# A change to a kernel

A Trainium2 kernel in raw Bass. Each change is traced through the code before it is run; then its result is given, and at the end why.

## The inputs

From the reference program:

~~~python
D_MODEL = 1024
BATCH = 1
SEQ = 256
DEPTH = 2
D_RNN = D_MODEL
N_LRU_BLOCKS = 8
LRU_BLOCK = D_RNN // N_LRU_BLOCKS
CONV_WIDTH = 4
CONV_PAD_LEFT = 1
LRU_C = 8.0
HEAD_DIM = 64
HEADS_PER_GROUP = 4
WINDOWS = (128, 512, 2048)
DILATIONS = (1, 4, 16)
N_GROUPS = len(WINDOWS)
N_ATT_HEADS = N_GROUPS * HEADS_PER_GROUP
ATT_WIDTH = N_ATT_HEADS * HEAD_DIM
ATT_OUT = HEADS_PER_GROUP * HEAD_DIM
ROT_DIM = HEAD_DIM // 4
ROPE_THETA = 500000.0
BAND_BLOCK = 64
N_BRANCHES = 2
IN_WIDTH = 2 * D_RNN + 3 * ATT_WIDTH + N_BRANCHES * D_MODEL
D_FF = 2816
N_EXPERTS = 8
TOP_K = 2
D_EXPERT = 3584
N_DENSE = (DEPTH + 1) // 2
N_MOE = DEPTH // 2
RMS_EPS = 1e-6
kernel_name = "hybrid_rglru_dilated_attn_moe_encoder"
_drawn_inputs = setup_inputs
def setup_inputs(seed: int = 0) -> dict:
    key = jax.random.key(seed)
    ks = jax.random.split(key, 24)
    f32 = jnp.float32
    def nrm(k, shape, fan_in):
        return jax.random.normal(k, shape, f32) * (fan_in ** -0.5)
    u = jax.random.uniform(ks[10], (DEPTH, 2, D_RNN), f32, 0.9, 0.999)
    a0 = u ** (1.0 / LRU_C)
    lru_lambda = jnp.log(a0) - jnp.log1p(-a0)
    return {
        "x": jax.random.normal(ks[0], (BATCH, SEQ, D_MODEL), f32),
        "norm_mix_g": 1.0 + 0.02 * jax.random.normal(ks[1], (DEPTH, D_MODEL), f32),
        "w_in": nrm(ks[2], (DEPTH, D_MODEL, IN_WIDTH), D_MODEL),
        "conv_w": nrm(ks[3], (DEPTH, CONV_WIDTH, D_RNN), CONV_WIDTH),
        "conv_b": 0.02 * jax.random.normal(ks[4], (DEPTH, D_RNN), f32),
        "w_rgate": nrm(ks[5], (DEPTH, 2, N_LRU_BLOCKS, LRU_BLOCK, LRU_BLOCK), LRU_BLOCK),
        "b_rgate": 0.02 * jax.random.normal(ks[6], (DEPTH, 2, D_RNN), f32),
        "w_igate": nrm(ks[7], (DEPTH, 2, N_LRU_BLOCKS, LRU_BLOCK, LRU_BLOCK), LRU_BLOCK),
        "b_igate": 0.02 * jax.random.normal(ks[8], (DEPTH, 2, D_RNN), f32),
        "lru_lambda": lru_lambda,
        "w_proj_lru": nrm(ks[11], (DEPTH, D_RNN, D_MODEL), D_RNN),
        "w_proj_att": nrm(ks[12], (DEPTH, ATT_OUT, D_MODEL), ATT_OUT),
        "w_out": nrm(ks[13], (DEPTH, D_MODEL, D_MODEL), D_MODEL),
        "norm_ffn_g": 1.0 + 0.02 * jax.random.normal(ks[14], (DEPTH, D_MODEL), f32),
        "w_dense_gate": nrm(ks[15], (N_DENSE, D_MODEL, D_FF), D_MODEL),
        "w_dense_up": nrm(ks[16], (N_DENSE, D_MODEL, D_FF), D_MODEL),
        "w_dense_down": nrm(ks[17], (N_DENSE, D_FF, D_MODEL), D_FF),
        "w_router": nrm(ks[18], (N_MOE, D_MODEL, N_EXPERTS), D_MODEL),
        "w_exp_gate": nrm(ks[19], (N_MOE, N_EXPERTS, D_MODEL, D_EXPERT), D_MODEL),
        "w_exp_up": nrm(ks[20], (N_MOE, N_EXPERTS, D_MODEL, D_EXPERT), D_MODEL),
        "w_exp_down": nrm(ks[21], (N_MOE, N_EXPERTS, D_EXPERT, D_MODEL), D_EXPERT),
        "final_norm_g": 1.0 + 0.02 * jax.random.normal(ks[22], (D_MODEL,), f32),
    }
def setup_inputs(seed=0):
    import zlib
    import numpy as np
    out = dict(_drawn_inputs(seed))
    spreads = {}
    factors = {'b_rgate': 3.326, 'b_igate': 2.945, 'final_norm_g': 2.824}
    for name, (base, spread) in spreads.items():
        noise = np.random.default_rng([zlib.crc32(name.encode()), seed]).standard_normal(out[name].shape)
        drawn = base * np.exp(spread * noise) if base else spread * noise
        out[name] = __import__('jax').numpy.asarray(drawn.astype(out[name].dtype))
    for name, factor in factors.items():
        out[name] = (out[name] * factor).astype(out[name].dtype)
    return out
~~~

## The kernel

This version passes the check below. Parts that the changes do not touch are left out, as marked.

~~~python
from collections import deque
from contextlib import ExitStack
import numpy as np
import concourse.bass as bass
from concourse import mybir
F32 = mybir.dt.float32
F32R = mybir.dt.float32r
I32 = mybir.dt.int32
ALU = mybir.AluOpType
ACT = mybir.ActivationFunctionType
AX = mybir.AxisListType
P = 128
D = 1024
KT = D // P
T = 256
TB = T // P
DEPTH = 2
CB = 512
HEADS, SLOTS, GROUPS, DH = 12, 4, 3, 64
QK = 2 * HEADS * DH
VW = HEADS * DH
WINDOWS, DILATIONS = (128, 512, 2048), (1, 4, 16)
UNITS = TB * SLOTS
PAIRS = UNITS // 2
KEYS = T + 2 * P
RES = 4
F_DENSE, F_EXP, EXPERTS = 2816, 3584, 8
EPS = 1e-6
SCALE = DH ** -0.5
NEG = -1e30
PART = 2048
HALF = PART // 2
R = 6
H = 4
LAG = 3
MIXER = ([(("x", n), "n", i) for i in range(2) for n in range(2)]
# ... lines 37 to 41 left out
DSTEPS = F_DENSE // CB
STRIP = 32
GROUPS_E = 3
CAP = STRIP * GROUPS_E
LANES = P // STRIP
UNITS_E = 2
LANE_W = F_EXP // (UNITS_E * LANES)
UNIT_W = LANES * LANE_W
UNIT_TILES = LANE_W // STRIP
UNIT_PARTS = 2 * KT
def dense_order():
    out = []
    for c in range(DSTEPS + 1):
        kind, parts = ("n", 2) if c < DSTEPS else ("h", 1)
        step = [((w, c), kind, i) for w in ("gate", "up") for i in range(parts)]
        out += sorted(step, key=lambda part: part[2]) if c == 0 else step
        if c:
            out += [(("down", c - 1, n), "n", 0) for n in range(2)]
    return out[:-1] + [(("down", DSTEPS, 0), "s", 0)] + out[-1:]
def expert_order():
    out = [("in", u, kt + k, m) for u in range(UNITS_E) for kt in range(0, KT, 2) for m in range(2) for k in range(2)]
    return out + [("down", d) for d in range(UNITS_E * UNIT_TILES // 2)]
E_ORDER = expert_order()
E_PARTS = len(E_ORDER)
N_IN = E_ORDER.index(("down", 0))
N_DOWN = E_PARTS - N_IN
AT_COMBINE = [2, 2, 4, 4]
WHOLE = N_DOWN // 4 * 4
HID_TURNS = TB * (P // STRIP) ** 2
PUT_OFF = 3
E_TURNS = 4
TURNED_G = GROUPS_E * (P // STRIP)
SLOW = 2
SETS = 4
ROW_ACT = 12
ROW_DVE = 5
BY_GROUP = (2, 0, 1)
def schedule():
    steps = []
    def norm_half(k, n):
        steps.extend([("xg", k, n), ("sq", k, n)])
# ... lines 83 to 87 left out
        def at(gap, *what):
            side.setdefault(gap, []).extend(what)
# ... lines 90 to 155 left out
            def turns(name, half):
                c = name[1] - 1
                if c < 0 or c == DSTEPS - 1 or name[0] == "down":
                    at_ = None
                else:
                    at_ = half + 4 * (name[0] == "up")
                out = [("tt", L, c, g) for g in {0: (0, 1), 1: (2,), 2: (3,), 3: (4, 5), 4: (6,), 5: (7,)}.get(at_, ())]
                return out + [("tc", L, c)] * (at_ == 5)
# ... lines 164 to 184 left out
STEPS = schedule()
# ... lines 186 to 218 left out
HALF_AT, LAST_HALF, PAIR, FREED, KIND, TURN, N_TURN, N_HALF, HIGHS = tables()
STATIC_PARTS = N_HALF // 2
assert E_PARTS % SLOW == 0 and LANE_W % STRIP == 0 and UNIT_W <= PART
WIDE = R + H
def wide_ring():
    loads = [(STATIC_PARTS + R - 1 - i) // R for i in range(R)] + [0] * (WIDE - R)
    place, value = [], []
    for m in range(EXPERTS * E_PARTS):
        p = (STATIC_PARTS + m) % R if m < R else m if m < WIDE else place[m - WIDE]
        loads[p] += 1
        place.append(p)
        value.append(16 * loads[p])
    return place, value, loads
PLACE, LANDED_AT, LOADS = wide_ring()
C_ID, C_IOTA, C_BEFORE, C_ONES = 0, P, 2 * P, 3 * P
C_MASK = 4 * P
C_COS = C_MASK + TB * KEYS
C_SIN = C_COS + TB * 8
C_LOW = C_SIN + TB * 8
C_END = C_LOW + EXPERTS * EXPERTS
V_CONVW = 0
V_CONVB = V_CONVW + DEPTH * 4 * KT
V_BR = V_CONVB + DEPTH * KT
V_BI = V_BR + DEPTH * 2 * KT
V_LAM = V_BI + DEPTH * 2 * KT
V_ROUTER = V_LAM + DEPTH * 2 * KT
V_END = V_ROUTER + KT * EXPERTS
def build(nc, stream, e_in, e_down, gates_w, x_in, norms, consts_in, vecs_in, out, tokens, table):
    with ExitStack() as ctx:
        def keep(name, shape, dt=F32, into=ctx):
            return into.enter_context(nc.sbuf_tensor(name, shape, dt))
        def sem(name):
            return ctx.enter_context(nc.semaphore(name))
# ... lines 252 to 262 left out
        xn = keep("xn", [P, TB, D])
        gain = keep("gain", [P, D])
        const = keep("const", [P, C_END])
        vec = keep("vec", [P, V_END])
        NC = DEPTH * 2 * KT
# ... lines 268 to 344 left out
        bank = [ctx.enter_context(nc.psum_tensor(f"bank{i}", [P, CB], F32)) for i in range(4)]
        mid = ctx.enter_context(nc.psum_tensor("mid", [P, 2, CB], F32))
        turn = [ctx.enter_context(nc.psum_tensor(f"turn{i}", [P, CB], F32)) for i in range(2)]
        sT = xn[:, :, :].rearrange("p b d -> p (b d)")[:, 0:4 * N_DOWN * STRIP].rearrange(
            "p (s d t) -> p s d t", s=4, d=N_DOWN)
        early = [bank[0][:, :], bank[1][:, :], bank[2][:, :]]
        late = [bank[3][:, :], mid[:, 0, :], mid[:, 1, :]]
        def acc(p, b):
            return mid[:, b, :] if p == 2 else bank[2 * p + b][:, :]
# ... lines 354 to 356 left out
        before = const[:, C_BEFORE:C_BEFORE + P]
# ... lines 358 to 368 left out
        ms, sd, rstd = (small[:, 2 * i:2 * i + 2] for i in range(3))
# ... lines 370 to 398 left out
        rstd_ready = sem("inverse_deviation_ready")
# ... lines 400 to 451 left out
        g_full = sem("gather_full")
        g_ready = sem("gathered")
# ... lines 454 to 457 left out
        summed = sem("output_added")
        row_act = sem("output_rows_scalar_steps")
        row_dve = sem("output_rows_vector_steps")
        row_blank = sem("output_rows_blank")
        row_stored = sem("output_rows_stored")
        pick_s = sem("pick_steps")
        pick_ready = sem("picks_ready")
        pick_landed = [sem(f"pick_landed{i}") for i in range(2 * TB)]
        picked_added = sem("picked_added")
        zeroed = sem("zeroed")
        out_sem = sem("out_landed")
        final_sum = sem("final_squares_summed")
        idle_s = sem("root_table_fetched")
        done = sem("final_ready")
        def product_done(eng, key):
            eng.wait_ge(used, LAST_HALF[key])
        def bank_full(eng, idx):
            eng.wait_ge(turned, idx + 1)
        def bank_read(eng, idx):
            eng.wait_ge(turn_free[idx % 2], idx // 2 + 1)
        def split_hi(act, h):
            part = h // 2
            if h == 0:
                act.wait_ge(first_landed, 16)
            elif h % 2 == 0 or h == 1:
                act.wait_ge(landed[part % R], 16 * (part // R + 1))
            if h >= H:
                act.wait_ge(used, h - H + 1)
            lo = (h % 2) * HALF
            n = CB if h == 0 else HALF
            nc.scalar.activation(w_hi[:, h % H, 0:n], raw[:, part % R, lo:lo + n],
                                 ACT.Copy).then_inc(hi_ready, 1)
        def split_lo(dve, h):
            part = h // 2
            lo = (h % 2) * HALF
            dve.wait_ge(hi_ready, h + 1)
            nc.vector.tensor_tensor(w_lo[:, h % H, :], raw[:, part % R, lo:lo + HALF],
                                    w_hi[:, h % H, :].bitcast(F32), ALU.subtract).then_inc(lo_ready, 1)
        def half_of(key, part):
            return HALF_AT[key, part]
        def scans_done(L, d, hf):
            return (L * 2 + d) * KT + 4 * (hf + 1)
        def evac_value(key, n=0):
            return FREED[key][n] + TB
        def evacuated(eng, key, n=0):
            eng.wait_ge(pair_free[PAIR[key][n]], evac_value(key, n))
        def mid_before(L, use):
            lru = min(use, 8)
            at_ = use - lru
            return L * (8 + PAIRS) + use, L * (8 * 4 + UNITS) + 4 * lru + 2 * at_
        def by_residue(a):
            return a.rearrange("p n (j r) -> p n r j", r=RES)
        def xslice(n):
            return slice(n * CB, (n + 1) * CB)
        gain_row, ones_row = qk[0:1, 0, 0:D], qk[0:1, 1, 0:P]
        def x_done(eng, k, n, b):
            L = (k - 1) // 2
            if k == 0:
                eng.wait_ge(s_x[n], 16)
                return
            if k % 2:
                key = (L, ("out", n))
            else:
                key = (L, ("down", DSTEPS, 0) if n == 0 else ("down", DSTEPS - 1, 1))
            eng.wait_ge(pair_free[PAIR[key][0]], FREED[key][0] + b + 1)
        U0 = N_HALF
        E_LAST = EXPERTS * E_PARTS
        ROUNDS = [0, EXPERTS, 2 * EXPERTS + 1]
        def each_expert(eng, pas):
            if pas == 0:
                for e in range(EXPERTS):
                    yield e
            else:
                with eng.Fori(0, EXPERTS) as e:
                    yield e
        FETCHES = [0, EXPERTS - 1, 2 * EXPERTS - 1]
        ENDS = ((0, 0, early[0]), (1, 0, early[1]), (0, 1, early[2]), (1, 1, late[0]))
        def column(e):
            return slice(e, e + 1) if type(e) is int else bass.ds(e, 1)
        def is_first(pas, e):
            return pas == 0 and type(e) is int and e == 0
        def is_last(pas, e):
            return pas == 0 and type(e) is int and e == EXPERTS - 1
        def outputs_from(pas):
            return (-EXPERTS, 1, EXPERTS + 2)[pas]
        def turns_from(pas):
            return E_TURNS * outputs_from(pas)
        def seven(pas, e):
            return pas == 0 and not is_last(pas, e)
        def gT_of(pas, e):
            return gTs[e % 2] if pas == 0 else gTs[0]
        def weights_of(pas, i, e):
            if pas:
                return raw[:, i % SLOW, :]
            if e or i >= R:
                return wide[:, PLACE[e * E_PARTS + i], :]
            return raw[:, PLACE[i], :]
        def set_of(n):
            n = n % SETS
            return (sums_a, sums_w)[n // (SETS // 2)][:, n % (SETS // 2), :, :]
        def part_landed(eng, pas, i, e):
            if pas == 0:
                m = e * E_PARTS + i
                eng.wait_ge(landed[PLACE[m]], LANDED_AT[m])
            else:
                p = i % SLOW
                eng.wait_ge(landed[p], 16 * (LOADS[p] + (pas - 1) * E_LAST // SLOW + i // SLOW + 1)
                            + e * (16 * E_PARTS // SLOW))
        def expert_part(i, e):
            if E_ORDER[i][0] == "in":
                return e_in[e * N_IN + i, :, :], UNIT_W
            return e_down[e * N_DOWN + (i - N_IN), :, :], PART
        block = ctx.enter_context(nc.Block())
        @block.sync
        def _(sp):
            def load(slot_, part):
                sp.dma_start(raw[:, slot_, :], stream[part, :, :]).then_inc(landed[slot_], 16)
            def load_x(n):
                sp.dma_start(x[:, :, xslice(n)], x_in.rearrange("(b p) d -> p b d", p=P)[:, :, xslice(n)]
                             ).then_inc(s_x[n], 16)
            load_x(0)
            sp.dma_start(raw[:, 0, 0:HALF], stream[0, :, 0:HALF]).then_inc(first_landed, 16)
            sp.dma_start(raw[:, 0, HALF:PART], stream[0, :, HALF:PART]).then_inc(landed[0], 16)
            load_x(1)
            for i in range(1, R):
                load(i, i)
            with sp.Fori(1, STATIC_PARTS // R) as j:
                for i in range(R):
                    sp.wait_ge(lo_ready, 2 * R * j + 2 * (i + 1) - 2 * R)
                    load(i, j * R + i)
            for part in range(STATIC_PARTS // R * R, STATIC_PARTS):
                sp.wait_ge(lo_ready, 2 * (part - R + 1))
                load(part % R, part)
            def load_expert(place, slot_, i, e):
                source, w = expert_part(i, e)
                sp.dma_start(place[:, slot_, 0:w], source).then_inc(landed[slot_], 16)
            for m in range(R):
                sp.wait_ge(lo_ready, 2 * (STATIC_PARTS + m - R + 1))
                load_expert(raw, PLACE[m], m, 0)
            def expert_loads(u0):
                with sp.Fori(0, EXPERTS - 1) as e:
                    for i in range(E_PARTS):
                        sp.wait_ge(used, u0 + i + 1 + e * E_PARTS)
                        if i + SLOW < E_PARTS:
                            load_expert(raw, i % SLOW, i + SLOW, e)
                        else:
                            load_expert(raw, i % SLOW, i + SLOW - E_PARTS, e + 1)
                for i in range(E_PARTS - SLOW):
                    sp.wait_ge(used, u0 + E_LAST - E_PARTS + i + 1)
                    load_expert(raw, i % SLOW, i + SLOW, EXPERTS - 1)
            for m in range(R, E_LAST):
                sp.wait_ge(used, U0 if m < WIDE else U0 + m - WIDE + 1)
                load_expert(wide, PLACE[m], m % E_PARTS, m // E_PARTS)
            sp.wait_ge(route_ready, 1)
            n = sp.value_load(most_i[0:1, 0:1], min_val=0, max_val=T)
            with sp.If(n > CAP):
                for pas in (1, 2):
                    for i in range(SLOW):
                        sp.wait_ge(used, U0 + pas * E_LAST)
                        load_expert(raw, i, i, 0)
                    expert_loads(U0 + pas * E_LAST)
            for b in range(TB):
                for n in range(2):
                    sp.wait_ge(done, 2 * b + n + 1)
                    sp.dma_start(out[b * P:(b + 1) * P, xslice(n)], xn[:, b, xslice(n)]).then_inc(out_sem, 16)
            sp.wait_ge(out_sem, 16 * 2 * TB)
        @block.gpsimd
        def _(pool):
            def load_gain(k):
                pool.dma_start(gain[:, :], norms[k:k + 1, :].to_broadcast([P, D])).then_inc(s_gain, 16)
            pool.wait_ge(landed[R - 1], 16)
            pool.dma_start(wg[:, :, :, :, :].rearrange("p a b n d -> p (a b n d)"),
                           gates_w[0, :, :]).then_inc(s_wg, 16)
            pool.dma_start(const[:, P:C_END], consts_in[:, P:C_END]).then_inc(s_const, 16)
            for s in STEPS:
                if s[0] == "xg" and s[2] == 1:
                    pool.wait_ge(xn_ready, 2 * TB * (s[1] + 1))
                    load_gain(s[1] + 1)
                elif s == ("evac", 0, ("out", 0)):
                    product_done(pool, (0, ("att", 0)))
                    pool.dma_start(wg[:, :, :, :, :].rearrange("p a b n d -> p (a b n d)"),
                                   gates_w[1, :, :]).then_inc(s_wg, 16)
            pool.wait_ge(ms_ready, 2 * DEPTH)
            nc.gpsimd.memset(slot[:, :, :], -1.0).then_inc(blank, 1)
            nc.gpsimd.memset(share[:, :, :], 0.0).then_inc(blank, 1)
            nc.gpsimd.memset(selT[:, :].bitcast(F32), 0.0).then_inc(selT_ready, 1)
            for n in range(2):
                nc.gpsimd.memset(spare[:, 2 * n:2 * n + 2, :], 0.0).then_inc(selT_ready, 1)
            pool.wait_ge(s_gain, 16 * 2 * DEPTH)
            pool.wait_ge(xs_ready, 2 * TB)
            pool.dma_start(tokens.rearrange("(b p) d -> p b d", p=P), xs[:, :, :]).then_inc(stored, 16)
            nc.gpsimd.memset(y_rows[:, :], 0.0).then_inc(row_blank, 1)
            pool.wait_ge(row_blank, 1)
            pool.dma_start(table[0:1, :], y_rows[0:1, :]).then_inc(row_stored, 16)
            pool.wait_ge(stored, 16)
            def fetch(n, e):
                pool.wait_ge(index_ready, n + 1 + e)
                nc.gpsimd.indirect_dma_start(fetched[0:CAP, :], None, tokens,
                                             bass.IndirectOffsetOnAxis(ap=index[0:CAP, 0:1], axis=0)).then_inc(rows_landed, 16)
            for e in range(EXPERTS - 1):
                if e:
                    pool.wait_ge(g_turned, TURNED_G * e)
                fetch(FETCHES[0], e)
                pool.wait_ge(row_dve, ROW_DVE * (e + 1))
                pool.dma_start(table[1 + e * CAP:1 + (e + 1) * CAP, :], y_rows[0:CAP, :]).then_inc(row_stored, 16)
            pool.wait_ge(row_stored, 16 * EXPERTS)
            pool.wait_ge(pick_ready, 2 * TB)
            for k in range(2):
                for b in range(TB):
                    nc.gpsimd.indirect_dma_start(picked[:, 2 * b + k, :], None, table,
                                                 bass.IndirectOffsetOnAxis(ap=pick_i[:, k, b:b + 1], axis=0)
                                                 ).then_inc(pick_landed[2 * b + k], 16)
            pool.wait_ge(route_ready, 1)
            n = pool.value_load(most_i[0:1, 0:1], min_val=0, max_val=T)
            with pool.If(n > CAP):
                pool.wait_ge(used, U0 + E_LAST)
                for blank_ in (y_hi, y_lo):
                    nc.gpsimd.memset(blank_[:, :].bitcast(F32), 0.0).then_inc(y_blank, 1)
                for pas in (1, 2):
                    for e in range(EXPERTS):
                        pool.wait_ge(g_turned, TURNED_G * (FETCHES[pas] + e))
                        fetch(FETCHES[pas], e)
        @block.scalar
        def _(act):
            act.dma_start(gain_row, norms[0:1, :]).then_inc(s_gain0, 16)
            act.dma_start(const[:, 0:P], consts_in[:, 0:P]).then_inc(s_id, 16)
            act.dma_start(vec[:, :], vecs_in).then_inc(s_vec, 16)
            hi = [0]
            def turn_high(dst, src, idx):
                bank_full(act, idx)
                nc.scalar.activation(dst, src, ACT.Copy).then_inc(turn_hi, 1)
                hi[0] += 1
            ahead = [0]
            def split_half():
                if ahead[0] < N_HALF:
                    split_hi(act, ahead[0])
                ahead[0] += 1
            def square(k, n, b, place, ready=sq_sum):
                if n == 0 and b == 0 and k:
                    act.wait_ge(ms_ready, k)
                nc.scalar.activation(place, x[:, b, xslice(n)], ACT.Square,
                                     accum_out=ss[:, n, b:b + 1]).then_inc(ready, 1)
            def deviation(k):
                act.wait_ge(ms_ready, k + 1)
                nc.scalar.activation(sd, ms, ACT.Sqrt).then_inc(sd_ready, 1)
            for s in STEPS:
# ... lines 704 to 730 left out
                elif kind == "evac":
# ... lines 732 to 737 left out
                    if what in ("x", "y", "qkv"):
                        product_done(act, key)
                        act.wait_ge(rstd_ready, 2 * L + 1)
                        if what == "y" and n == 0:
                            act.wait_ge(rope_done, 2 * (L + 1))
# ... lines 743 to 748 left out
                        nc.scalar.activation(dst, acc(p, 0)[:, 0:w], ACT.Copy,
                                             scale=rstd[:, 0:1]).then_inc(pair_free[p], 1)
                    elif what in ("g0", "g1"):
                        product_done(act, key)
# ... lines 753 to 757 left out
                        for b in range(TB):
                            dst = qk[:, b, xslice(n)] if what == "g1" else sg0[:, b, xslice(n)]
                            nc.scalar.activation(dst, acc(p, b), ACT.Copy,
                                                 scale=rstd[:, b:b + 1]).then_inc(pair_free[p], 1)
                    elif what == "gate":
                        product_done(act, key)
                        act.wait_ge(rstd_ready, 2)
                        w = CB if n < DSTEPS else 2 * P
                        if n >= 2:
# ... lines 767 to 813 left out
                elif kind == "le":
# ... lines 815 to 817 left out
                    for q in range(4):
                        n = 4 * hf + q
                        col = (L * 2 + d) * KT + n
                        nc.scalar.activation(rg[:, n, :], rg[:, n, :], ACT.Exp,
                                             scale=rate[:, 1, col:col + 1]).then_inc(decay_ready, 1)
                elif kind == "lb":
                    nc.scalar.activation(root[:, :, :], root[:, :, :], ACT.Sqrt).then_inc(sq_ready, 1)
                elif kind == "lf":
                    _, L, pr = s
                    act.wait_ge(lru_full, 4 * L + pr + 1)
                    nc.scalar.activation(lru_hi[:, 2 * pr:2 * pr + 2, :], gy[:, 2 * pr:2 * pr + 2, :],
                                         ACT.Copy).then_inc(lru_hi_ready, 1)
                elif kind == "tq":
                    idx = TURN[s]
                    bank_full(act, idx)
                    act.wait_ge(scanned, scans_done(s[1], 1, int(s[2] in (2, 3))))
                    nc.scalar.activation(qkT[:, s[2], :, :],
                                         turn[idx % 2][:, :].rearrange("p (a t) -> p a t", a=2),
                                         ACT.Copy).then_inc(turn_free[idx % 2], 1)
                elif kind == "am":
                    _, L, w = s
# ... lines 839 to 844 left out
                elif kind == "ap":
# ... lines 846 to 848 left out
                    for q in range(2):
                        idx = TURN[s] + q
                        bank_full(act, idx)
                        nc.scalar.activation(pt[q][:, :, :],
                                             turn[idx % 2][:, :].rearrange("p (a t) -> p a t", a=4),
                                             ACT.Copy).then_inc(turn_free[idx % 2], 1)
                elif kind == "av":
                    b, a = s[2] // 2, s[2] % 2
# ... lines 857 to 864 left out
                elif kind == "tc":
                    c = s[2]
                    act.wait_ge(hid_turned, HID_TURNS * (c + 1))
                    if c >= 2:
                        product_done(act, (0, ("down", c - 2, 1)))
                    nc.scalar.activation(hT_hi[c % 2][:, :, :], hidT[:, :, :], ACT.Copy).then_inc(turn_hi, 1)
                elif kind == "th":
                    c = s[2]
                    w = 4 if c < DSTEPS else 2
                    for b in range(TB):
# ... lines 875 to 877 left out
                        turn_high(hT_hi[c % 2][:, 0:w, b * P:(b + 1) * P],
                                  turn[idx % 2][:, 0:w * P].rearrange("p (k t) -> p k t", k=w), idx)
            act.wait_ge(rstd_ready, 2 * DEPTH)
            for n in range(2):
                for b in range(TB):
                    nc.scalar.activation(xs[:, b, xslice(n)], xn[:, b, xslice(n)], ACT.Copy,
                                         scale=rstd[:, b:b + 1]).then_inc(xs_ready, 1)
            act.wait_ge(top_ready, 1)
            nc.scalar.activation(lg[:, :, :], lg[:, :, :], ACT.Exp).then_inc(share_exp, 1)
            def experts(pas):
                u0 = U0 + pas * E_LAST
                y0 = outputs_from(pas)
                q0 = pas * EXPERTS * UNITS_E
                def gathered():
                    if pas:
                        act.wait_ge(g_turned, TURNED_G * FETCHES[pas])
                    for j in range(2):
                        act.wait_ge(g_full, 2 * pas + j + 1)
                        nc.scalar.activation(gTs[0][:, 4 * j:4 * j + 4, :],
                                             early[j][:, 0:4 * CAP].rearrange("p (k t) -> p k t", k=4),
                                             ACT.Copy).then_inc(g_ready, 1)
                def output(e):
                    act.wait_ge(y_blank, 2)
                    act.wait_ge(used, u0 + e * E_PARTS)
                    nc.scalar.activation(y_hi[0:CAP, xslice(0)], turn[0][0:CAP, :], ACT.Copy).then_inc(y_act, 1)
                    nc.scalar.activation(yt[0:2 * STRIP, :], turn[1][2 * STRIP:P, :], ACT.Copy).then_inc(y_act, 1)
                    nc.scalar.activation(yt[2 * STRIP:CAP, :], turn[0][CAP:P, :], ACT.Copy).then_inc(y_act, 1)
                    act.wait_ge(y_dve, 3 * y0 + 2 + e * 3)
                    act.wait_ge(y_act, 4 * y0 + 3 + e * 4)
                    nc.scalar.activation(y_hi[0:CAP, xslice(1)], yt[0:CAP, :], ACT.Copy).then_inc(y_act, 1)
                def output_rows(e):
                    def piece(dst, src):
                        nc.scalar.activation(dst, src, ACT.Copy).then_inc(row_act, 1)
                    act.wait_ge(used, u0 + e * E_PARTS)
                    act.wait_ge(selT_ready, 3)
                    piece(yt[64:96, :], late[2][0:32, :])
                    piece(high_0[0:32, :], late[2][64:96, :])
                    piece(high_0[64:96, :], late[2][96:128, :])
                    piece(high_1[64:96, :], late[2][32:64, :])
                    piece(high_1[0:32, :], turn[0][96:128, :])
                    piece(yt[0:64, :], turn[1][0:64, :])
                    piece(low_1[64:96, :], turn[1][96:128, :])
                    piece(high_0[32:64, :], turn[1][32:64, :])
                    piece(low_0[0:32, :], turn[1][64:96, :])
                    piece(low_0[32:64, :], turn[1][64:96, :])
                    act.wait_ge(row_dve, ROW_DVE * (e - 1) + 1)
                    piece(low_1[32:64, :], high_1[0:32, :])
                    piece(high_1[32:64, :], high_1[0:32, :])
                gathered()
                for e in each_expert(act, pas):
                    if is_last(pas, e):
                        act.wait_ge(route_ready, 1)
                        most_reg.append(act.value_load(most_i[0:1, 0:1], min_val=0, max_val=T))
                    if pas:
                        output(e)
                    elif e:
                        output_rows(e)
                    for u in range(UNITS_E):
                        act.wait_ge(used, u0 + (u + 1) * UNIT_PARTS - 2 + e * E_PARTS)
                        for n_, t_ in enumerate(BY_GROUP):
                            if not is_first(pas, e) or u:
                                act.wait_ge(hT_turned, GROUPS_E * (q0 + u - 1) + n_ + 1 + e * (GROUPS_E * UNITS_E))
                            nc.scalar.activation(eh[t_][:, :], early[t_][:, 0:LANE_W],
                                                 ACT.Silu).then_inc(e_silu, 1)
            def last_deviation(b):
                act.wait_ge(ms_ready, 2 * DEPTH + b + 1)
                nc.scalar.activation(sd[:, b:b + 1], ms[:, b:b + 1], ACT.Sqrt).then_inc(sd_ready, 1)
            def ends(pas, between=False):
                y0 = outputs_from(pas)
                nc.scalar.activation(idle, ident[:, 0:1], ACT.Sqrt).then_inc(idle_s, 1)
                if pas == 0:
                    act.wait_ge(rows_done, 1)
                else:
                    act.wait_ge(used, U0 + (pas + 1) * E_LAST)
                nc.scalar.activation(yt[2 * STRIP:CAP, :], turn[0][CAP:P, :], ACT.Copy).then_inc(y_act, 1)
                act.wait_ge(used, U0 + (pas + 1) * E_LAST)
                nc.scalar.activation(yt[0:2 * STRIP, :], turn[1][2 * STRIP:P, :], ACT.Copy).then_inc(y_act, 3)
                for i, (b, n, _) in enumerate(ENDS):
                    if between and i == 3:
                        last_deviation(0)
                    act.wait_ge(summed, 4 * (y0 + EXPERTS) + i + 1)
                    square(2 * DEPTH, n, b, xn[:, b, xslice(n)], final_sum)
            most_reg = []
            experts(0)
            with act.If(most_reg[0] > CAP):
                ends(0)
                for pas in (1, 2):
                    experts(pas)
                    ends(pas)
                last_deviation(0)
                last_deviation(1)
            with act.Else():
                ends(0, between=True)
                last_deviation(1)
        @block.tensor
        def _(pe):
            def turn_bank(idx):
                if idx >= 2:
                    pe.wait_ge(turn_free[idx % 2], idx // 2)
                return turn[idx % 2]
            def gemm(key, part, hh, s_hi, s_lo, highs=0, banks=(), low=0):
                kind = KIND[key]
                kts, cols, width = {"n": (2, CB, 1), "h": (4, 2 * P, 1), "w": (1, CB, 2), "s": (2, CB, 2)}[kind]
                last_kt = (1 if (key, 1) not in HALF_AT else 2) * 2 * kts - 1
# ... lines 982 to 1019 left out
            def stay_busy(times):
                key = (DEPTH - 1, ("out", 0))
                evacuated(pe, key)
                for _ in range(times):
                    nc.tensor.matmul(acc(PAIR[key][0], 1)[:, 0:2 * P], ident, const[:, 0:2 * P],
                                     start=True, stop=True)
# ... lines 1026 to 1199 left out
                             stop=True).then_inc(rank_full, 1)
            nc.tensor.matmul(late[0][:, 0:EXPERTS], ones, mask[:, 0, :], start=True, stop=False)
            nc.tensor.matmul(late[0][:, 0:EXPERTS], ones, mask[:, 1, :], start=False,
                             stop=True).then_inc(count_full, 1)
            stay_busy(1)
            def gather(j):
                for k in range(4):
                    kt = 4 * j + k
                    for b in range(TB):
                        ins = nc.tensor.matmul(early[j][:, k * CAP:(k + 1) * CAP], xs[:, b, kt * P:(kt + 1) * P],
                                               sel[:, b, :], start=b == 0, stop=b == TB - 1)
                ins.then_inc(g_full, 1)
            def combine(i):
                b, n = i // 2, i % 2
                rows = selT[:, b * P:(b + 1) * P]
                nc.tensor.matmul(turn[i % 2][:, :], rows, y_hi[:, xslice(n)], start=True, stop=False)
                nc.tensor.matmul(turn[i % 2][:, :], rows, y_lo[:, xslice(n)], start=False,
                                 stop=True).then_inc(e_turned, 1)
            def strip(s_):
                return slice(STRIP * s_, STRIP * (s_ + 1))
            def experts(pas):
                c0, y0 = ROUNDS[pas], outputs_from(pas)
                q0 = pas * EXPERTS * UNITS_E
                def outputs_ready(e):
                    pe.wait_ge(y_act, 4 * (y0 + 1) + e * 4)
                    pe.wait_ge(y_dve, 3 * (y0 + 1) + e * 3)
                pe.wait_ge(sel_ready, TB * (c0 + 1))
                if pas:
                    pe.wait_ge(summed, 4 * y0)
                for j in range(2):
                    pe.wait_ge(xs_ready, TB * (j + 1))
                    gather(j)
                pe.wait_ge(route_ready, 1)
                for e in each_expert(pe, pas):
# ... lines 1234 to 1236 left out
                    for i, (what, *which) in enumerate(E_ORDER):
                        for m, at_ in enumerate(AT_COMBINE):
                            if i == at_ and pas:
                                if m == 0:
                                    outputs_ready(e)
                                    pe.wait_ge(selT_ready, pas * EXPERTS + 3 + e)
                                if m >= 2:
                                    pe.wait_ge(summed, 4 * y0 + m - 1 + e * 4)
                                combine(m)
                        part_landed(pe, pas, i, e)
                        w_ = weights_of(pas, i, e)
                        if what == "in":
                            u, kt, m = which
                            if i == 0:
                                pe.wait_ge(g_ready, 2 * (pas + 1))
                                if not is_first(pas, e):
                                    pe.wait_ge(g_turned, TURNED_G * FETCHES[pas] + e * TURNED_G)
                            if kt == 0 and not (is_first(pas, e) and u == 0):
                                pe.wait_ge((e_silu, e_hid)[m], GROUPS_E * (q0 + u) + e * (GROUPS_E * UNITS_E))
                            if kt == 0 and u == 0 and m == 1 and pas == 0 and e:
                                pe.wait_ge(row_act, ROW_ACT * (e - 1) + 4)
                            for t_ in range(GROUPS_E):
                                for r in range(LANES):
                                    ins = nc.tensor.matmul((early, late)[m][t_][strip(r), 0:LANE_W], gT[:, kt, strip(t_)],
                                                           w_[:, r * LANE_W:(r + 1) * LANE_W],
                                                           start=kt == 0, stop=kt == KT - 1)
                        else:
                            if i == N_IN and pas:
                                pe.wait_ge(summed, 4 * y0 + 4 + e * 4)
                            elif i == N_IN and e:
                                pe.wait_ge(row_act, ROW_ACT * e)
# ... lines 1268 to 1285 left out
                                def term(bank_, lane, h_, b_, from_=0, to=N_DOWN - 1):
                                    return nc.tensor.matmul(bank_[strip(lane), :], h_, b_, start=d == from_, stop=d == to)
# ... lines 1288 to 1349 left out
        def _(dve):
            links = [0]
            hi = [0]
            def link(ins):
                ins.then_inc(chain, 1)
                links[0] += 1
                dve.wait_ge(chain, links[0])
            def turn_low(dst, dst_hi, src, idx):
                hi[0] += 1
                dve.wait_ge(turn_hi, hi[0])
                nc.vector.tensor_tensor(dst, src, dst_hi.bitcast(F32),
                                        ALU.subtract).then_inc(turn_free[idx % 2], 1)
            def inverse_deviation(k):
                if k < 2 * DEPTH:
                    dve.wait_ge(sq_sum, 4 * (k + 1))
                link(nc.vector.tensor_tensor(ms, ss[:, 0, :], ss[:, 1, :], ALU.add))
                nc.vector.tensor_scalar(ms, ms, 1.0 / D, EPS, ALU.mult, ALU.add).then_inc(ms_ready, 1)
                dve.wait_ge(sd_ready, k + 1)
                nc.vector.reciprocal(rstd, sd).then_inc(rstd_ready, 1)
                dve.wait_ge(rstd_ready, k + 1)
            def rates(stage):
                r0, r1, r2 = rate[:, 0, :], rate[:, 1, :], rate[:, 2, :]
                TERMS = 9
# ... lines 1373 to 1398 left out
            def split_half():
                if ahead[0] < N_HALF:
                    split_lo(dve, ahead[0])
                ahead[0] += 1
            last_sum = {}
            nc.vector.memset(ones_row, 1.0).then_inc(ones_ready, 1)
            for s in STEPS:
# ... lines 1406 to 1553 left out
                elif kind == "rope":
                    _, L, i = s
                    z = qk[:, :, :].rearrange("p b (h w) -> p b h w", w=DH)
                    NH = QK // DH
# ... lines 1558 to 1561 left out
                    W = TB * NH * 8
# ... lines 1563 to 1719 left out
            def select(col):
                for b in range(TB):
                    nc.vector.tensor_scalar(sel[:, b, :], iota[:, 0:CAP], slot[:, b, col], None,
                                            ALU.is_equal).then_inc(sel_ready, 1)
# ... lines 1724 to 1737 left out
            def add_output(n, b, half, place, col):
                dve.wait_ge(e_turned, n)
                xs_ = x[:, b, xslice(half)]
                nc.vector.scalar_tensor_tensor(out=xs_, in0=place, scalar=share[:, b, col],
                                               in1=xs_, op0=ALU.mult, op1=ALU.add).then_inc(summed, 1)
            def experts(pas):
# ... lines 1744 to 1746 left out
                def output(e):
                    dve.wait_ge(y_act, 4 * y0 + 1 + e * 4)
                    nc.vector.tensor_tensor(y_lo[0:CAP, xslice(0)], turn[0][0:CAP, :],
                                            y_hi[0:CAP, xslice(0)].bitcast(F32), ALU.subtract).then_inc(y_dve, 1)
                    dve.wait_ge(y_act, 4 * y0 + 2 + e * 4)
                    half = yt[0:2 * STRIP, :]
                    nc.vector.tensor_tensor(half, turn[1][0:2 * STRIP, :], half, ALU.add).then_inc(y_dve, 1)
                    dve.wait_ge(y_act, 4 * y0 + 4 + e * 4)
                    nc.vector.tensor_tensor(y_lo[0:CAP, xslice(1)], yt[0:CAP, :],
                                            y_hi[0:CAP, xslice(1)].bitcast(F32), ALU.subtract).then_inc(y_dve, 1)
                def step(ins, n):
                    ins.then_inc(pick_s, 1)
                    dve.wait_ge(pick_s, n)
# ... lines 1760 to 1783 left out
                def add_picked():
                    for k in range(2):
                        for b in range(TB):
                            dve.wait_ge(pick_landed[2 * b + k], 16)
                            if k:
                                dve.wait_ge(picked_added, b + 1)
                            nc.vector.scalar_tensor_tensor(
                                out=x[:, b, :], in0=picked[:, 2 * b + k, :], scalar=pick[:, 2 + k, b:b + 1],
                                in1=x[:, b, :], op0=ALU.mult, op1=ALU.add).then_inc(picked_added, 1)
                c0 = ROUNDS[pas]
                def turn_fetched(e):
                    dve.wait_ge(rows_landed, 16 * (FETCHES[pas] + 1) + e * 16)
                    gT = gT_of(pas, e + 1)
                    for t_ in range(GROUPS_E):
                        own_ = fetched[STRIP * t_:STRIP * (t_ + 1), :].rearrange("p (k f) -> p k f", f=P)
                        for z in range(P // STRIP):
                            lanes = slice(STRIP * z, STRIP * (z + 1))
                            nc.vector.transpose(gT[lanes, :, STRIP * t_:STRIP * (t_ + 1)],
                                                own_[:, :, lanes]).then_inc(g_turned, 1)
# ... lines 1803 to 1816 left out
                    def last_sum_of(d):
                        n = e * N_DOWN + d
                        own_ = set_of(n)
                        w_ = weights_of(pas, N_IN + d, e)
                        dve.wait_ge(w_second, n + 1)
                        nc.vector.tensor_tensor(own_[:, 3, :], w_[:, 2 * CB:3 * CB], own_[:, 2, :],
                                                ALU.subtract).then_inc(w_sums, 1)
# ... lines 1824 to 1839 left out
                def turn_selection(n, e):
                    dve.wait_ge(sel_ready, TB * n + e * TB)
                    for j in range(GROUPS_E):
                        for r in range(P // STRIP):
                            lanes = slice(STRIP * r, STRIP * (r + 1))
                            nc.vector.transpose(
                                rows[STRIP * j:STRIP * (j + 1), :].rearrange("p (b t) -> p b t", b=TB)[:, :, lanes],
                                sel[lanes, :, STRIP * j:STRIP * (j + 1)]).then_inc(rows_turned, 1)
# ... lines 1848 to 1852 left out
                for e in each_expert(dve, pas):
# ... lines 1854 to 1900 left out
                    for u in range(UNITS_E):
# ... lines 1902 to 1906 left out
                        for n_, t_ in enumerate(BY_GROUP):
                            dve.wait_ge(e_silu, done_ + n_ + 1 + e * step_e)
                            nc.vector.tensor_tensor(eh[t_][:, :], late[t_][:, 0:LANE_W], eh[t_][:, :],
                                                    ALU.mult).then_inc(e_hid, 1)
                        for n_, t_ in enumerate(BY_GROUP):
                            dve.wait_ge(e_hid, done_ + n_ + 1 + e * step_e)
                            nc.vector.transpose(
                                hT[:, u * UNIT_TILES:(u + 1) * UNIT_TILES, STRIP * t_:STRIP * (t_ + 1)],
# ... lines 1915 to 1926 left out
            def ends(pas):
                y0, te = outputs_from(pas), turns_from(pas) + EXPERTS * E_TURNS
                last = slice(EXPERTS, EXPERTS + 1)
                dve.wait_ge(picked_added, 2 * TB)
                if pas == 0:
                    dve.wait_ge(rows_done, 1)
                else:
                    dve.wait_ge(used, U0 + (pas + 1) * E_LAST)
                nc.vector.tensor_copy(y_end[0:CAP, :], turn[0][0:CAP, :]).then_inc(y_dve, 1)
                dve.wait_ge(used, U0 + (pas + 1) * E_LAST)
                dve.wait_ge(y_act, 4 * (y0 + EXPERTS) + 4)
                half = yt[0:2 * STRIP, :]
                nc.vector.tensor_tensor(half, turn[1][0:2 * STRIP, :], half, ALU.add).then_inc(y_dve, 2)
                for i in range(4):
                    add_output(te + i + 1, *ENDS[i], last)
                if pas:
                    dve.wait_ge(final_sum, 4 * (pas + 1))
            def last_norm():
                dve.wait_ge(s_gain, 16 * 2 * DEPTH)
                def mean(b):
                    one = slice(b, b + 1)
                    dve.wait_ge(final_sum, TB + 1 + b)
                    link(nc.vector.tensor_tensor(ms[:, one], ss[:, 0, one], ss[:, 1, one], ALU.add))
                    nc.vector.tensor_scalar(ms[:, one], ms[:, one], 1.0 / D, EPS, ALU.mult, ALU.add).then_inc(ms_ready, 1)
                def inverse(b):
                    one = slice(b, b + 1)
                    dve.wait_ge(sd_ready, 2 * DEPTH + b + 1)
                    nc.vector.reciprocal(rstd[:, one], sd[:, one]).then_inc(rstd_ready, 1)
                    dve.wait_ge(rstd_ready, 2 * DEPTH + b + 1)
                def scaled(b, n):
                    nc.vector.scalar_tensor_tensor(
                        out=xn[:, b, xslice(n)], in0=x[:, b, xslice(n)], scalar=rstd[:, b:b + 1],
                        in1=gain[:, xslice(n)], op0=ALU.mult, op1=ALU.mult).then_inc(done, 1)
                mean(0)
                inverse(0)
                scaled(0, 0)
                mean(1)
                scaled(0, 1)
                inverse(1)
                scaled(1, 0)
                scaled(1, 1)
            most_reg = []
            experts(0)
            linked = links[0]
            with dve.If(most_reg[0] > CAP):
                ends(0)
                for pas in (1, 2):
                    nc.vector.tensor_scalar(slot[:, :, :], slot[:, :, :], -float(CAP), None,
                                            ALU.add).then_inc(zeroed, 1)
                    dve.wait_ge(zeroed, pas)
# ... lines 1977 to 1983 left out
def pack_cols(w, kt, cols):
    return w.reshape(kt, P, cols).transpose(1, 0, 2)
def part_of(w, kind, i):
    if kind == "s":
        return pack_cols(w, 2, D).reshape(P, 2, 2, CB).transpose(0, 2, 1, 3).reshape(P, PART)
    kt = {"n": 4, "h": 8, "w": 2}[kind]
    return pack_cols(w[i * kt * P:(i + 1) * kt * P], kt, w.shape[1]).reshape(P, PART)
# ... lines 1991 to 1993 left out
    def put(*part):
        nonlocal n
        out[n] = part_of(*part)
        n += 1
# ... lines 1998 to 2031 left out
def expert_weights(inp):
    both = np.stack([inp["w_exp_gate"][0], inp["w_exp_up"][0]], axis=1)
    both = both.reshape(EXPERTS, 2, KT // 2, 2, P, UNITS_E, UNIT_W).transpose(0, 5, 2, 1, 3, 4, 6)
    down = inp["w_exp_down"][0].reshape(EXPERTS, UNITS_E, LANES, UNIT_TILES, STRIP, D).transpose(0, 1, 3, 2, 4, 5)
    down = down.reshape(EXPERTS, N_DOWN, 2, P, D).transpose(0, 1, 3, 2, 4)
    return (np.ascontiguousarray(both).reshape(EXPERTS * N_IN, P, UNIT_W),
            np.ascontiguousarray(down).reshape(EXPERTS * N_DOWN, P, PART))
def token_order():
    return np.arange(T).reshape(T // RES, RES).transpose().reshape(T)
# ... lines 2041 to 2063 left out
def by_channel(a):
    a = a.reshape(a.shape[:-1] + (a.shape[-1] // P, P))
    return np.moveaxis(a, -1, 0).reshape(P, -1)
def kernel(**inputs):
# ... lines 2068 to 2084 left out
    aps = [nc.dram_tensor(f"in_{k}", a.shape, mybir.dt.from_np(a.dtype), kind="ExternalInput").ap()
           for k, a in arrays.items()]
    out = nc.dram_tensor("out_x", (T, D), F32, kind="ExternalOutput").ap()
    tokens = nc.dram_tensor("tokens", (T, D), F32, kind="Internal").ap()
    table = nc.dram_tensor("table", (1 + (EXPERTS - 1) * CAP, D), F32, kind="Internal").ap()
# ... lines 2090 to 2093 left out
~~~

## The check

Each version is built for the chip and then run in the instruction-level simulator with its race detector on. The run must end, and the outputs must be finite and agree with the reference within bounds. A version can fail by a data race, a semaphore race, a deadlock, NaN or inf, wrong values, a read of memory that it has not written, or a refusal by the build. The simulator fills memory that was never written with NaN and refuses most reads of bytes that still belong to an earlier tile.

## Change 1, to the kernel above

~~~diff
--- before.py
+++ after.py
@@ -466,6 +466,8 @@
         picked_added = sem("picked_added")
         zeroed = sem("zeroed")
         out_sem = sem("out_landed")
+        gained = sem("last_block_times_gain")
+        last_done = sem("last_quarter_ready")
         final_sum = sem("final_squares_summed")
         idle_s = sem("root_table_fetched")
         done = sem("final_ready")
@@ -616,10 +618,9 @@
                         sp.wait_ge(used, U0 + pas * E_LAST)
                         load_expert(raw, i, i, 0)
                     expert_loads(U0 + pas * E_LAST)
-            for b in range(TB):
-                for n in range(2):
-                    sp.wait_ge(done, 2 * b + n + 1)
-                    sp.dma_start(out[b * P:(b + 1) * P, xslice(n)], xn[:, b, xslice(n)]).then_inc(out_sem, 16)
+            for i, (b, n) in enumerate(((0, 0), (0, 1), (1, 0))):
+                sp.wait_ge(done, i + 1)
+                sp.dma_start(out[b * P:(b + 1) * P, xslice(n)], xn[:, b, xslice(n)]).then_inc(out_sem, 16)
             sp.wait_ge(out_sem, 16 * 2 * TB)
         @block.gpsimd
         def _(pool):
@@ -669,6 +670,11 @@
                                                  ).then_inc(pick_landed[2 * b + k], 16)
             pool.wait_ge(route_ready, 1)
             n = pool.value_load(most_i[0:1, 0:1], min_val=0, max_val=T)
+            def times_gain(pas):
+                for n_ in range(2):
+                    pool.wait_ge(summed, 4 * (outputs_from(pas) + EXPERTS) + 2 * n_ + 2)
+                    nc.gpsimd.tensor_tensor(picked[:, 0, xslice(n_)], x[:, 1, xslice(n_)], gain[:, xslice(n_)],
+                                            ALU.mult).then_inc(gained, 1)
             with pool.If(n > CAP):
                 pool.wait_ge(used, U0 + E_LAST)
                 for blank_ in (y_hi, y_lo):
@@ -677,6 +683,9 @@
                     for e in range(EXPERTS):
                         pool.wait_ge(g_turned, TURNED_G * (FETCHES[pas] + e))
                         fetch(FETCHES[pas], e)
+                times_gain(2)
+            with pool.Else():
+                times_gain(0)
         @block.scalar
         def _(act):
             act.dma_start(gain_row, norms[0:1, :]).then_inc(s_gain0, 16)
@@ -894,7 +903,7 @@
                     for j in range(2):
                         act.wait_ge(g_full, 2 * pas + j + 1)
                         nc.scalar.activation(gTs[0][:, 4 * j:4 * j + 4, :],
-                                             early[j][:, 0:4 * CAP].rearrange("p (k t) -> p k t", k=4),
+                                             late[1 + j][:, 0:4 * CAP].rearrange("p (k t) -> p k t", k=4),
                                              ACT.Copy).then_inc(g_ready, 1)
                 def output(e):
                     act.wait_ge(y_blank, 2)
@@ -942,6 +951,13 @@
             def last_deviation(b):
                 act.wait_ge(ms_ready, 2 * DEPTH + b + 1)
                 nc.scalar.activation(sd[:, b:b + 1], ms[:, b:b + 1], ACT.Sqrt).then_inc(sd_ready, 1)
+            def last_quarter():
+                act.wait_ge(gained, 2)
+                act.wait_ge(rstd_ready, 2 * DEPTH + 2)
+                nc.scalar.activation(xn[:, 1, xslice(1)], picked[:, 0, xslice(1)], ACT.Copy,
+                                     scale=rstd[:, 1:2]).then_inc(last_done, 1)
+                act.wait_ge(last_done, 1)
+                act.dma_start(out[P:2 * P, xslice(1)], xn[:, 1, xslice(1)]).then_inc(out_sem, 16)
             def ends(pas, between=False):
                 y0 = outputs_from(pas)
                 nc.scalar.activation(idle, ident[:, 0:1], ACT.Sqrt).then_inc(idle_s, 1)
@@ -966,9 +982,11 @@
                     ends(pas)
                 last_deviation(0)
                 last_deviation(1)
+                last_quarter()
             with act.Else():
                 ends(0, between=True)
                 last_deviation(1)
+                last_quarter()
         @block.tensor
         def _(pe):
             def turn_bank(idx):
@@ -1206,7 +1224,7 @@
                 for k in range(4):
                     kt = 4 * j + k
                     for b in range(TB):
-                        ins = nc.tensor.matmul(early[j][:, k * CAP:(k + 1) * CAP], xs[:, b, kt * P:(kt + 1) * P],
+                        ins = nc.tensor.matmul(late[1 + j][:, k * CAP:(k + 1) * CAP], xs[:, b, kt * P:(kt + 1) * P],
                                                sel[:, b, :], start=b == 0, stop=b == TB - 1)
                 ins.then_inc(g_full, 1)
             def combine(i):
@@ -1247,8 +1265,9 @@
                         w_ = weights_of(pas, i, e)
                         if what == "in":
                             u, kt, m = which
+                            if u == 0 and kt == 0:
+                                pe.wait_ge(g_ready, 2 * pas + 1 + m)
                             if i == 0:
-                                pe.wait_ge(g_ready, 2 * (pas + 1))
                                 if not is_first(pas, e):
                                     pe.wait_ge(g_turned, TURNED_G * FETCHES[pas] + e * TURNED_G)
                             if kt == 0 and not (is_first(pas, e) and u == 0):
@@ -1963,8 +1982,9 @@
                 mean(1)
                 scaled(0, 1)
                 inverse(1)
-                scaled(1, 0)
-                scaled(1, 1)
+                dve.wait_ge(gained, 1)
+                nc.vector.tensor_scalar(xn[:, 1, xslice(0)], picked[:, 0, xslice(0)], rstd[:, 1:2], None,
+                                        ALU.mult).then_inc(done, 1)
             most_reg = []
             experts(0)
             linked = links[0]
~~~

### Trace

1. Hunks in order.
- New semaphores `gained` and `last_done`.
- SP stores three output quarters, on `done` 1, 2 and 3, and still waits for `out_sem` 64.
- Pool gains `times_gain(pas)`: it waits on `summed`, writes `picked[:, 0, :]` from `x[:, 1, :]` and `gain`, and increments `gained`. It runs in both the `If` and a new `Else`.
- ACT's `gathered` reads `late[1 + j]` instead of `early[j]`.
- ACT gains `last_quarter` with a scaled copy and a DMA to `out`, called in both branches.
- PE's `gather` writes `late[1 + j]`.
- PE's `g_ready` wait becomes `2 * pas + 1 + m` at `u == 0 and kt == 0`.
- DVE replaces two `scaled` calls by one `tensor_scalar` on `picked`.

2. Shape of the moved gather. `late[1]` is `mid[:, 0, :]` and `late[2]` is `mid[:, 1, :]`, each 512 fp32, one bank. The gather writes 4 * 96 = 384 columns, so each half stays in one bank. Each column group runs b = 0 with start and then b = 1, one group after another, so a later group's start clears no group that is still accumulating. The layout matches the ACT read of `0:4 * CAP`.

3. Does anyone still read `mid` when the gather starts in pass 0? PE first waits `sel_ready` for TB * (0 + 1) = 2. `select` reads `slot`, which DVE derives from the ranks. The routing's PSUM reads are partly left out, so which bank holds each of them cannot be printed here. Of the printed ones, the count sits in `late[0]` = `bank[3]`, which the gather does not touch, and PE waits `route_ready` before the experts.

4. May the first expert start on half of gT? `E_ORDER` begins kt0 m0, kt1 m0, kt0 m1, kt1 m1, kt2 m0. At i = 0 the wait is `g_ready` 1, so gT tiles 0 to 3 are written. Items i = 0 and i = 1 read tiles 0 and 1 only and write `early` = banks 0, 1, 2. At i = 2, m = 1 waits for `g_ready` 2. Tile 4 is first read after that. The data dependency holds.

5. Bank conflict during the overlap? While ACT may still copy from `late[2]`, PE writes only banks 0 to 2. The first write to `late[1]` and `late[2]` is at i = 2, behind `g_ready` 2, which follows both ACT reads. The Trainium skill's PSUM page puts the collision at the same bank and quadrant, and these banks differ. The old wait at i = 0 protected `early` against the ACT gather reads; no such reads remain.

6. Later experts and passes. For e = 1 in pass 0, `g_ready` 1 or 2 is already met, and the separate `g_turned` wait stays at i = 0. For pass 1 the waits are 3 and 4, for pass 2 they are 5 and 6; ACT gives two per pass, so 2, 4, 6. Each pass meets its own increments.

7. Is `mid` free at the gather of pass 1? `outputs_from(1)` is 1, so PE waits `summed` 4, which is all of `ends(0)`. `ENDS` reads `early[0]`, `early[1]`, `early[2]` and `late[0]`, not `mid`. The last expert's readers of `late[1]` and `late[2]` are the DVE multiplies, which precede these sums. For pass 2 the wait is `summed` 40: 4 + 32 + 4. The same reasoning applies.

8. When does Pool overwrite `picked[:, 0, :]`? In the `Else` branch the waits are 4 * (-8 + 8) + 2 = 2, then 4. `ENDS` sums (0,0), (1,0), (0,1), (1,1), so 2 means x[1] left half is final and 4 means the right half is. All of `ends` comes after `dve.wait_ge(picked_added, 2 * TB)`, thus DVE's reads of `picked`, and the DMAs that filled it, are finished. The path through `summed` closes both the overwrite and the `x` read.

9. Many-token branch: `times_gain(2)` waits 4 * (10 + 8) + 2 = 74, then 76. Pass 2 starts at 40, its experts end at 72, and `ends(2)` reaches 76. Pool has issued its fetches by then. The counts agree with ACT's `4 * (y0 + EXPERTS) + i + 1`.

10. Does `picked` share bytes with something live at the end, such as `y_end`? Its allocation is left out. It was live until `picked_added` 4, during the last expert. Nothing printed maps another name onto it, so no fault can be built, but some uncertainty remains.

11. `gain`: the loads are k = 1 to 4, total 64, and Pool waited `s_gain` 16 * 2 * DEPTH = 64 before the token store. No later load exists. Pool's `tensor_tensor` has SBUF operands only, so its lack of a PSUM port does not matter.

12. `last_quarter`. `gained` 2 covers the right half of `picked`. `rstd_ready` 6 is four norms plus two inverses. The square of (1,1) used `xn[:, 1, xslice(1)]` as its scratch place; DVE's `mean(1)` waits `final_sum` 4 before the inverse, so `rstd_ready` 6 also orders that earlier ACT write. `last_done` 1 stands between the copy and the DMA. ACT can issue DMAs, as its first lines do.

13. DVE tail. `inverse(1)` waits for its own `rstd_ready` 6, then `gained` 1 covers the left half. Pool may be writing the right half then, in other bytes. `done` becomes 3, which SP's third store needs. The removed `scaled(1, 1)` has no waiter left. Values are (x * gain) * rstd, the same product in another order.

14. Does `out_sem` close? SP adds 48, ACT adds 16, and SP waits for 64, the total. No partial wait can be met by the other queue's DMA.

15. Cycle check: Pool waits on DVE sums; DVE waits on `gained` only after `ends` and its means; ACT gives both deviations before `last_quarter`. Nothing DVE needs follows ACT's new waits.

16. Forecast: no fault follows from the printed lines. The riskiest new access is Pool's write to `picked[:, 0, :]`, closed by `pool.wait_ge(summed, ...)` behind `dve.wait_ge(picked_added, 2 * TB)`; next is the reuse of `mid`, closed by `sel_ready` and by `g_ready` 2. The unseen placement of `picked` and the hidden routing reads keep some doubt.

Verdict before the run: it passes the check (chance of passing: 84 in 100).

### Result

The version passed the check. It also gave the right result on a Trainium2 chip.

## Why change 1 passed

A near version failed with a data race:

~~~text
PsumBankConflict: PSUM bank conflict (core 0): PE WRITE(mid) and the earlier Activation READ(mid) both use PSUM bank 5, partitions 0-31, and nothing orders them: the earlier instruction is Activation instruction #524 and engine PE is only synchronized with Activation instructions through #523.
Prior Instruction I-3329 : ACT Activation wait:S[gather_full]>=2 out=[dt.float32@gT0_set+384:[[768, 128], [1, 384]]] in=[dt.float32@mid_set+512:[[1024, 128], [1, 384]], 0, 1, 0] func=ActivationFunctionType.Copy  update:S[gathered]++1
[cut]
~~~

From that version to this one:

~~~diff
--- before.py
+++ after.py
@@ -1266,6 +1266,6 @@
                         if what == "in":
                             u, kt, m = which
-                            if (u, m) == (0, 0) and kt in (0, 4):
-                                pe.wait_ge(g_ready, 2 * pas + 1 + kt // 4)
+                            if u == 0 and kt == 0:
+                                pe.wait_ge(g_ready, 2 * pas + 1 + m)
                             if i == 0:
                                 if not is_first(pas, e):
~~~

The easiest place to break is `mid`. `gather(j)` now fills `late[1 + j]`, and ACT copies it into `gTs[0]`, while PE may already be in the first expert. `E_ORDER` begins kt 0, m 0; kt 1, m 0; kt 0, m 1. The first two parts write only `early`, banks 0 to 2, and read gT tiles 0 and 1. The third writes all of `late`, both banks of `mid` included.

With `if u == 0 and kt == 0:` the wait `2 * pas + 1 + m` is 1 before part 0 and 2 before part 2 in pass 0. The value 2 follows both ACT copies.

The near version waited only at m 0, for 1 at kt 0 and for 2 at kt 4, which is i = 8. Its parts 2 and 3 therefore wrote `late` knowing only the first copy. The message says just this: PE's write to `mid`, bank 5, against ACT's #524 reading `mid_set+512` after `gather_full` 2, with PE synchronized only through #523.

The wait at kt 4 kept the gT data right but not the bank. The rule that nothing may leave such a pair unordered comes from the message. The Trainium skill's PSUM page adds that engines meeting in one bank and quadrant raise a collision error.

The trace in hindsight. The forecast was right. Steps 4 and 5 decided it: the first write to `late[2]` is at i = 2, "behind `g_ready` 2". Recounted, the waits of 1 and 2, and 3 to 6 in later passes, agree with two increments per pass.

Two are thin. Step 3 cites "PE waits `route_ready` before the experts"; that wait stands after both `gather` calls, so it guards nothing in the gather. Step 12's `final_sum` 4 orders the scratch write only in the `Else` path; with more passes DVE's wait for 12 in `ends` does it.

Steps 3 and 10 rested on left-out lines. The simulator pass settles those doubts for the path run, and the chip result shows right values there. Which branch ran is not printed.

To carry over. When one early wait is split into staged waits, place each before the first instruction that reads the new data and also before the first that overwrites the PSUM bank still being copied from, following the real issue order.
